# A change to a kernel

A Trainium2 kernel in Tile. Each change is traced through the code before it is run; then its result is given, and at the end why.

## The reference

~~~python
import jax, jax.numpy as jnp
from jax import lax
import numpy as np
D_MODEL = 2048
BATCH = 1
SEQ = 512
DEPTH = 1
D_HGRN = D_MODEL // 2
HGRN_HEAD_DIM = 128
HGRN_HEADS = D_HGRN // HGRN_HEAD_DIM
D_CONV = D_MODEL - D_HGRN
D_MIX = D_HGRN + D_CONV
CONV_WIDTH = 3
CHUNK = 64
D_FF = -(-8 * D_MODEL // (3 * 256)) * 256
EPS = 1e-6
SPLIT_SIZES = (D_HGRN, D_HGRN, D_HGRN, D_HGRN, D_HGRN, D_CONV, D_CONV, D_CONV)
D_IN_PROJ = sum(SPLIT_SIZES)
SPLIT_OFFSETS = [int(o) for o in np.cumsum(SPLIT_SIZES)[:-1]]
kernel_name = "bidir_hgrn2_shortconv_hybrid"
def _rmsnorm(x, w):
    x32 = x.astype(jnp.float32)
    y = x32 * lax.rsqrt(jnp.mean(x32 * x32, axis=-1, keepdims=True) + EPS)
    return (y * w.astype(jnp.float32)).astype(x.dtype)
def _lower_bounds(lb_param):
    c = jnp.cumsum(jax.nn.softmax(lb_param.astype(jnp.float32), axis=0), axis=0)
    return c - c[0:1]
def _chunk_recurrence(q, k, v, log_f):
    bsz, s, h, dk = q.shape
    dv = v.shape[-1]
    n = s // CHUNK
    def to_chunks(t):
        return t.reshape(bsz, n, CHUNK, h, t.shape[-1]).transpose(1, 0, 3, 2, 4)
    mask = jnp.tril(jnp.ones((CHUNK, CHUNK), dtype=bool))[:, :, None]
    def step(state, inp):
        qi, ki, vi, gi = inp
        b = jnp.cumsum(gi, axis=-2)
        o_inter = jnp.einsum('bhck,bhkv->bhcv', qi * jnp.exp(b), state)
        diff = b[..., :, None, :] - b[..., None, :, :]
        decay = jnp.exp(jnp.where(mask, diff, -jnp.inf))
        scores = jnp.einsum('bhtk,bhsk,bhtsk->bhts', qi, ki, decay)
        o_intra = jnp.einsum('bhts,bhsv->bhtv', scores, vi)
        b_last = b[..., -1:, :]
        new_state = state * jnp.exp(b_last)[..., 0, :, None] + jnp.einsum(
            'bhck,bhcv->bhkv', ki * jnp.exp(b_last - b), vi)
        return new_state, o_inter + o_intra
    state0 = jnp.zeros((bsz, h, dk, dv), jnp.float32)
    _, o = lax.scan(step, state0, (to_chunks(q), to_chunks(k), to_chunks(v), to_chunks(log_f)))
    return o.transpose(1, 0, 3, 2, 4).reshape(bsz, s, h, dv)
def _hgrn2_mixer(q_pre, fz_fwd, fz_bwd, i_pre, gate, lb_f, lb_b, norm_w):
    bsz, s, _ = q_pre.shape
    def heads(t):
        return t.reshape(bsz, s, HGRN_HEADS, HGRN_HEAD_DIM).astype(jnp.float32)
    q = jax.nn.silu(heads(q_pre))
    v = heads(i_pre)
    def gates(fz, lb):
        lb = lb.reshape(HGRN_HEADS, HGRN_HEAD_DIM)
        log_f = jnp.logaddexp(jnp.log(lb), jnp.log1p(-lb) + jax.nn.log_sigmoid(heads(fz)))
        return -jnp.expm1(log_f), log_f
    k_f, g_f = gates(fz_fwd, lb_f)
    k_b, g_b = gates(fz_bwd, lb_b)
    o_fwd = _chunk_recurrence(q, k_f, v, g_f)
    flip = lambda t: jnp.flip(t, axis=1)
    o_bwd = flip(_chunk_recurrence(flip(q), flip(k_b), flip(v), flip(g_b)))
    o = _rmsnorm(o_fwd + o_bwd, norm_w.reshape(HGRN_HEADS, HGRN_HEAD_DIM))
    o = o.reshape(bsz, s, D_HGRN) * jax.nn.silu(gate.astype(jnp.float32))
    return o.astype(q_pre.dtype)
def _short_conv_mixer(b_gate, c_gate, h, conv_w):
    u = c_gate * h
    rhs = conv_w[:, None, :].astype(u.dtype)
    y = lax.conv_general_dilated(u, rhs, window_strides=(1,), padding=((1, 1),),
                                 dimension_numbers=('NWC', 'WIO', 'NWC'),
                                 feature_group_count=D_CONV)
    return b_gate * y
def setup_inputs(seed: int = 0) -> dict:
    key = jax.random.key(seed)
    ks = jax.random.split(key, 12)
    f32 = jnp.float32
    nrm = lambda k, shape, fan_in: jax.random.normal(k, shape, f32) * (fan_in ** -0.5)
    return {
        "x": jax.random.normal(ks[0], (BATCH, SEQ, D_MODEL), f32),
        "attn_norm_w": 1.0 + 0.02 * jax.random.normal(ks[1], (DEPTH, D_MODEL), f32),
        "w_in": nrm(ks[2], (DEPTH, D_MODEL, D_IN_PROJ), D_MODEL),
        "lb_fwd": 0.1 * jax.random.normal(ks[3], (DEPTH, D_HGRN), f32),
        "lb_bwd": 0.1 * jax.random.normal(ks[4], (DEPTH, D_HGRN), f32),
        "hgrn_norm_w": 1.0 + 0.02 * jax.random.normal(ks[5], (DEPTH, D_HGRN), f32),
        "conv_w": nrm(ks[6], (DEPTH, CONV_WIDTH, D_CONV), CONV_WIDTH),
        "w_out": nrm(ks[7], (DEPTH, D_MIX, D_MODEL), D_MIX),
        "ffn_norm_w": 1.0 + 0.02 * jax.random.normal(ks[8], (DEPTH, D_MODEL), f32),
        "w_gate_up": nrm(ks[9], (DEPTH, D_MODEL, 2 * D_FF), D_MODEL),
        "w_down": nrm(ks[10], (DEPTH, D_FF, D_MODEL), D_FF),
        "final_norm_w": 1.0 + 0.02 * jax.random.normal(ks[11], (D_MODEL,), f32),
    }
def reference(x, attn_norm_w, w_in, lb_fwd, lb_bwd, hgrn_norm_w, conv_w, w_out,
              ffn_norm_w, w_gate_up, w_down, final_norm_w):
    lbs_f = _lower_bounds(lb_fwd)
    lbs_b = _lower_bounds(lb_bwd)
    for l in range(DEPTH):
        h = _rmsnorm(x, attn_norm_w[l])
        proj = jnp.einsum('bsd,de->bse', h, w_in[l])
        q_pre, fz_f, fz_b, i_pre, gate, b_gate, c_gate, h_conv = jnp.split(proj, SPLIT_OFFSETS, axis=-1)
        y_rec = _hgrn2_mixer(q_pre, fz_f, fz_b, i_pre, gate, lbs_f[l], lbs_b[l], hgrn_norm_w[l])
        y_conv = _short_conv_mixer(b_gate, c_gate, h_conv, conv_w[l])
        mixed = jnp.concatenate([y_rec, y_conv], axis=-1)
        x = x + jnp.einsum('bse,ed->bsd', mixed, w_out[l])
        h2 = _rmsnorm(x, ffn_norm_w[l])
        g, u = jnp.split(jnp.einsum('bsd,df->bsf', h2, w_gate_up[l]), 2, axis=-1)
        x = x + jnp.einsum('bsf,fd->bsd', jax.nn.silu(g) * u, w_down[l])
    return _rmsnorm(x, final_norm_w)
_drawn_inputs = setup_inputs
def setup_inputs(seed=0):
    import zlib
    import numpy as np
    out = dict(_drawn_inputs(seed))
    spreads = {}
    factors = {'hgrn_norm_w': 7.588, 'ffn_norm_w': 4.744, 'final_norm_w': 2.903}
    for name, (base, spread) in spreads.items():
        noise = np.random.default_rng([zlib.crc32(name.encode()), seed]).standard_normal(out[name].shape)
        drawn = base * np.exp(spread * noise) if base else spread * noise
        out[name] = __import__('jax').numpy.asarray(drawn.astype(out[name].dtype))
    for name, factor in factors.items():
        out[name] = (out[name] * factor).astype(out[name].dtype)
    return out
~~~

## The kernel

This version passes the check below. Parts that the changes do not touch are left out, as marked.

~~~python
import math
from contextlib import ExitStack
import concourse.bass as bass
import concourse.tile as tile
from concourse import mybir
F32 = mybir.dt.float32
F32R = mybir.dt.float32r
I32 = mybir.dt.int32
AF = mybir.ActivationFunctionType
ALU = mybir.AluOpType
PSUM = bass.MemoryType.PSUM
DRAM = bass.MemoryType.DRAM
P = 128
T = 512
DM = 2048
KT = DM // P
NH = 8
NCV = 8
CG = 3
DFF = 5632
FT = DFF // P
EPS = 1e-6
H = T // 2
QW = 8 * P
NJ = [8, 8, 6]
PDELAY, PRATE = 4, 4
PLAIN = [(), (1, 2, 4), (), ()]
RAWB, HLB = 4, 5
SPN, TPN, HPN = 39, 9, 19
C_ATT, C_LBF, C_LBB, C_HN, C_CV, C_FFN, C_FIN = 0, 16, 24, 32, 40, 64, 80
NSM = 96
def vap(t, off, dims):
    a = t[:]
    return bass.AP(a.tensor, a.offset + off, [list(a.ap[0])] + [list(d) for d in dims])
class K:
    def __init__(self, ctx, tc):
# ... lines 37 to 39 left out
        self.wp = self.pool(ctx, "wp", 3)
        self.dp = self.pool(ctx, "dp", 1, DRAM)
    def pool(self, ctx, name, bufs, space=None, **kw):
        if space is not None:
            kw["space"] = space
        return ctx.enter_context(self.tc.tile_pool(name=name, bufs=bufs, **kw))
    def nm(self, s):
        self.n += 1
        return f"{s}_{self.n}"
    def slot(self, dt=F32, pool=None):
        return (pool or self.tp).tile([P, T], dt, tag="s", name=self.nm("s"))
    def bank(self, tag):
        return self.ps.tile([P, T], F32, tag=tag, name=self.nm(tag), bufs=self.banks[tag])
    def constants(self, small):
# ... lines 54 to 58 left out
        nc.scalar.activation(warm, self.mhalf, AF.Sigmoid)
# ... lines 60 to 70 left out
    def rec_constants(self, pool):
# ... lines 72 to 74 left out
        for lb in range(7):
            if lb < 6:
                e = pool.tile([P, P], F32, tag="eq", name=f"eq{lb}", bufs=2)
# ... lines 78 to 82 left out
            self.masks.append(m)
# ... lines 84 to 91 left out
        rs = pool.tile([P, 16], F32, name="lb_r")
        nc.vector.reciprocal(out=rs, in_=ex)
        nc.vector.tensor_tensor(out=ex, in0=ex, in1=rs, op=ALU.mult)
# ... lines 95 to 99 left out
    def sub(self, out, a, b):
        self.nc.vector.tensor_tensor(out=out, in0=a, in1=b, op=ALU.subtract)
    def add(self, out, a, b):
        self.nc.vector.tensor_tensor(out=out, in0=a, in1=b, op=ALU.add)
    def mul(self, out, a, b):
        self.nc.vector.tensor_tensor(out=out, in0=a, in1=b, op=ALU.mult)
    def split(self, hi, lo, src):
        self.nc.scalar.copy(hi, src)
        self.sub(lo, src, hi.bitcast(F32))
    def split_scaled(self, hi, lo, src, w):
        self.nc.scalar.activation(hi, src, AF.Copy, scale=w)
        self.nc.vector.scalar_tensor_tensor(out=lo, in0=src, scalar=w, in1=hi.bitcast(F32),
                                            op0=ALU.mult, op1=ALU.subtract)
    def hl(self, src, w=None, pool=None):
        pool = pool or self.sp
        hi, lo = self.slot(F32R, pool), self.slot(F32R, pool)
        if w is None:
            self.split(hi, lo, src)
        else:
            self.split_scaled(hi, lo, src, w)
        return hi, lo
    def load(self, dram, n=DM, pieces=1):
        raw = self.wp.tile([P, DM], F32, tag="raw", name=self.nm("raw"), bufs=RAWB)
        c = n // pieces
        for i in range(pieces):
            s = slice(i * c, (i + 1) * c)
            self.nc.sync.dma_start(out=raw[:, s], in_=dram[:, s])
        return raw
    def wsplit(self, src, n=QW, pieces=1):
        hi = self.wp.tile([P, QW], F32R, tag="hi", name=self.nm("hi"), bufs=HLB)
        lo = self.wp.tile([P, QW], F32R, tag="lo", name=self.nm("lo"), bufs=HLB)
        c = n // pieces
        for i in range(pieces):
            s = slice(i * c, (i + 1) * c)
            self.split(hi[:, s], lo[:, s], src[:, s])
        return hi, lo
    def weights(self, dram, n=DM, pieces=1):
        raw = self.load(dram, n, pieces)
        p = max(1, pieces * QW // n)
        return [self.wsplit(raw[:, c:min(c + QW, n)], min(QW, n - c), p) for c in range(0, n, QW)]
    def mm3(self, out, ahi, alo, bhi, blo, start, stop, **kw):
        mm = self.nc.tensor.matmul
        mm(out, ahi, bhi, start=start, stop=False, **kw)
        mm(out, ahi, blo, start=False, stop=False, **kw)
        mm(out, alo, bhi, start=False, stop=stop, **kw)
    def gemm(self, ws, act, tick=None):
        ps = self.bank("g")
        n = len(act)
        for i, (k, (ah, al)) in enumerate(act):
# ... lines 149 to 155 stand in the diff
        nc = self.nc
        g = tn // P
        ps = self.bank("m")
        for i in range(g):
            nc.tensor.matmul(ps[:, i:i + 1], sq[:, i * P:(i + 1) * P], self.ones[:, 0:1],
                             start=True, stop=True)
        yield from self.rstd_sums(ps, n, tn, plus, over, fill)
    def rstd_sums(self, ps, n, tn=T, plus=None, over=None, fill=lambda n: None):
        nc = self.nc
        g = tn // P
        ms = self.const.tile([P, 4], F32, tag="rs_ms", name=self.nm("ms"), bufs=2)
        fill(3)
        if plus is not None:
            self.add(ms, ps[:, :g], plus)
        nc.vector.tensor_scalar(out=ms[:, :g], in0=ps[:, :g] if plus is None else ms, scalar1=1.0 / n, scalar2=EPS,
                                op0=ALU.mult, op1=ALU.add)
        rc = self.const.tile([P, 4], F32, tag="rs_rc", name=self.nm("rc"), bufs=2)
        nc.gpsimd.tensor_tensor(out=rc[:, :g], in0=ms[:, :g], in1=self.mhalf[:, :g], op=ALU.pow)
        if over is not None:
            nc.vector.reciprocal(out=ms[:, :g], in_=over[:, :g])
            self.mul(rc[:, :g], rc[:, :g], ms[:, :g])
        fill(2)
        diag = self.slot()
        nc.vector.tensor_tensor(
            out=vap(diag, 0, [[P, g], [1, P]]), in0=vap(self.ident, 0, [[0, g], [1, P]]),
            in1=vap(rc, 0, [[1, g], [0, P]]), op=ALU.mult)
        yield
        pb = self.bank("m")
        nc.tensor.matmul(pb[:, :tn], self.ones, diag[:, :tn], start=True, stop=True)
        yield rc, pb
    def stationary(self, Kt, B):
        kc = self.slot()
        self.nc.scalar.copy(vap(kc, 0, [[2 * B, T // (2 * B)], [B, 2], [1, B]]),
                            vap(Kt, 0, [[2 * B, T // (2 * B)], [T + B, 2], [1, B]]))
        return kc
    def recurrence(self, q, Kt, T1, V, res):
        nc = self.nc
        rp = self.rp
        Qt = rp.tile([P, 2, T], F32, tag="Q", name=self.nm("Q"))
        self.mul(Qt[:, 0, :], q, T1[:, 1, :])
        self.mul(Qt[:, 1, :], q, T1[:, 0, :])
        A = rp.tile([P, 4, T], F32, tag="A", name=self.nm("A"))
        kd = self.slot()
        self.add(kd, Kt[:, 0, :], Kt[:, 1, :])
        self.mul(kd, kd, q)
        kc = self.stationary(Kt, 1)
        yield
        yield
        dc = self.bank("m")
# ... lines 205 to 207 left out
        Ad = vap(A, 0, [[T + P, 4], [1, P]])
        self.mul(Ad, vap(self.ident, 0, [[0, 4], [1, P]]), vap(dc, 0, [[1, 4], [0, P]]))
        Tl, n = T1, T
        for lb in range(9):
            B = 1 << lb
            if B < P:
                ps = self.bank("r")
                for g in range(4):
                    dims = [[2 * B, P // (2 * B)], [T + B, 2], [1, B]]
                    nc.tensor.matmul(ps[:, g * P:(g + 1) * P], kc[:, g * P:(g + 1) * P],
                                     vap(Qt, g * P, dims), start=True, stop=True)
            elif B == P:
                ps = self.bank("r")
                for g in range(4):
                    d = g % 2
                    t = g ^ 1
                    nc.tensor.matmul(ps[:, g * P:(g + 1) * P], Kt[:, d, g * P:(g + 1) * P],
                                     Qt[:, 1 - d, t * P:(t + 1) * P], start=True, stop=True)
            else:
                for d in range(2):
                    ps = self.bank("r")
                    tq = 256 * (1 - d)
                    for j in range(2):
                        s = 2 * d + j
                        nc.tensor.matmul(ps[:, j * 256:(j + 1) * 256],
                                         Kt[:, d, s * P:(s + 1) * P],
                                         Qt[:, 1 - d, tq:tq + 256], start=True, stop=True)
                    nc.scalar.copy(A[:, 2 * d:2 * d + 2, tq:tq + 256],
                                   vap(ps, 0, [[256, 2], [1, 256]]))
                break
            np_ = T // (2 * B)
            kap = vap(Kt, 0, [[T + B, 2], [2 * B, np_], [1, B]])
            self.mul(kap, kap, vap(Tl, 1, [[n - 1, 2], [2, np_], [0, B]]))
            if 2 * B < P:
                kc = self.stationary(Kt, 2 * B)
            qb = vap(Qt, 0, [[2 * B, np_], [1, B]])
            self.mul(qb, qb, vap(Tl, n + 1, [[2, np_], [0, B]]))
            qf = vap(Qt, T + B, [[2 * B, np_], [1, B]])
            self.mul(qf, qf, vap(Tl, 0, [[2, np_], [0, B]]))
            if B < P:
                Tn = rp.tile([P, 2, n // 2], F32, tag=f"T{n // 2}", name=self.nm("T"))
                self.mul(Tn, vap(Tl, 0, [[n, 2], [2, n // 2]]), vap(Tl, 1, [[n, 2], [2, n // 2]]))
                Tl, n = Tn, n // 2
                nc.vector.copy_predicated(Ad, vap(self.masks[lb], 0, [[0, 4], [1, P]]),
                                          vap(ps, 0, [[P, 4], [1, P]]))
            else:
# ... lines 254 to 260 stand in the diff
        res.append(po)
def body(tc, xT, small, wi, wp, wo, wg, wd, out):
    with ExitStack() as ctx:
        k = K(ctx, tc)
        k.constants(small)
        k.sp = k.pool(ctx, "sp", SPN)
        k.tp = k.pool(ctx, "tp", TPN)
        k.ps = k.pool(ctx, "ps", 1, PSUM)
        k.banks = {"g": 4, "r": 3, "m": 1}
        x1d = k.dp.tile([KT, P, T], F32, name="x1d")
# ... lines 271 to 277 stand in the diff
        k.R = k.slot(pool=k.sp)
        k.rk = k.const.tile([P, 4], F32, name="rk")
        k.xsum = k.const.tile([P, 4], F32, name="xsum")
# ... lines 281 to 290 stand in the diff
        with tc.manual_schedule(engines=by_hand):
            ffn(k, forms, fd, rho, wg, wd, hfd, x1d, out)
def start(k, xT, wi, vd):
    nc = k.nc
    col = lambda i: k.sm[:, i:i + 1]
# ... lines 296 to 382 stand in the diff
    u, y = {}, {}
    first = []
    def gate(h, z):
        s = k.slot()
        nc.scalar.activation(s, z, AF.Sigmoid)
        yield
        k.mul(z, z, s)
        nc.sync.dma_start(out=gd[h], in_=z)
    def taps(j, h):
        k.mul(u[j], u[j], h)
        yield
        y[j] = h
        yield from conv(k, j, u.pop(j), h)
    def gated(j, b):
        m = y.pop(j)
        k.mul(m, m, b)
        nc.sync.dma_start(out=md[8 + j], in_=m)
        yield
        nc.scalar.activation(b, m, AF.Square)
        yield
        if first:
            k.add(k.ssum, k.ssum, b)
        else:
            nc.vector.tensor_copy(out=k.ssum, in_=b)
            first.append(j)
    make = []
    def unit(rows, done):
        make.append((lambda n=len(make): Proj(k, [wp[r] for r in rows], F, n > 1),
                     lambda unit, p: unit.post(p, done)))
    for c in range(CG):
        js = 2 * c, 2 * c + 1
        unit([33 + 3 * j for j in js], lambda i, z, js=js: u.update({js[i]: z}))
        unit([34 + 3 * j for j in js], lambda i, z, js=js: later.append(taps(js[i], z)))
        unit([32 + 3 * j for j in js], lambda i, z, js=js: later.append(gated(js[i], z)))
        for g in [(0,), (1,), (2, 3)][c]:
# ... lines 418 to 435 stand in the diff
                b12.append(k.slot())
                nc.sync.dma_start(out=vap(b12[-1], 0, [[H, 2], [1, H]]),
                                  in_=bass.AP(xT.tensor, xT.offset + j * P * T + H,
                                              [[T, P], [P * T, 2], [1, H]]))
        if i in (len(s.steps) - 4, len(s.steps) - 2):
            if not ws:
                raw = k.load(wp[0])
            c = len(ws) * QW
            ws.append(k.wsplit(raw[:, c:c + QW]))
    for j in range(8):
        k.split_scaled(hT[j][0][:, H:], hT[j][1][:, H:], b12[j // 2][:, (j % 2) * H:(j % 2 + 1) * H],
                       k.sm[:, C_ATT + j:C_ATT + j + 1])
    while later:
        if next(later[0], "end") == "end":
            later.pop(0)
    return ws
def heads(k, ctx, hT, w0, wi, wp, gd, vd, md):
    nc = k.nc
    rctx = ExitStack()
    k.rp = k.pool(rctx, "rp", 1, reuse_waits="tile")
    k.rec_constants(k.rp)
    col = lambda i: k.sm[:, i:i + 1]
# ... lines 458 to 470 stand in the diff
        for i, (kt, t) in enumerate((kt, t) for t in range(4) for kt in range(KT)):
            hi, lo = w[kt // 4]
            e = slice((kt % 4) * 256, (kt % 4 + 1) * 256)
# ... lines 474 to 481 stand in the diff
        for t, src in enumerate(srcs):
            v = k.rp.tile([P, 256], F32, tag="v", name=k.nm("v"), bufs=8)
            nc.scalar.activation(v, src, AF.Copy, scale=rk[:, t:t + 1])
# ... lines 485 to 503 stand in the diff
    def again():
        i = order[len(mhl)]
        if i in mixed:
            m = mixed[i]
        else:
            m = k.slot()
            nc.sync.dma_start(out=m, in_=md[i])
        mhl.append((i, k.hl(m, pool=k.hp if len(mhl) < 9 else None)))
    def keep(i, m):
        sq = k.slot()
        nc.scalar.activation(sq, m, AF.Square)
        k.add(ssum, ssum, sq)
        if i in order[-2:]:
            mixed[i] = m
        else:
            nc.sync.dma_start(out=md[i], in_=m)
    def head_rest(h, q, Kt, T1, vs):
        res = []
        yield from k.recurrence(q, Kt, T1, vs, res)
        g = k.slot()
        nc.sync.dma_start(out=g, in_=gd[h])
        o = k.slot()
        nc.scalar.copy(o, res[0])
        sq = k.slot()
        nc.scalar.activation(sq, o, AF.Square)
        yield
        for r in k.rstd_steps(sq, P):
            if r is None:
                yield
        k.mul(o, o, r[1])
# ... lines 534 to 555 stand in the diff
            nc.vector.tensor_scalar(out=T1[:, d, :], in0=T1[:, d, :],
                                    scalar1=k.omlb[:, c:c + 1], scalar2=k.lb[:, c:c + 1],
# ... lines 558 to 585 stand in the diff
def out_proj(k, xT, mhl, wo, x1d, fd):
    nc = k.nc
    F = {}
    spilled = ["t1", "t2", "b22", "t3"]
    def form(name, j, src):
        p = [p for p in FORMS if FORMS[p] == name][0]
        if p in PLAIN[0]:
            nc.sync.dma_start(out=fd[spilled.index(name), j, :, :H], in_=src)
            return
        f = k.slot(F32R, k.sp)
        k.split(f[:, :H], f[:, H:], src)
        if name in spilled:
            nc.sync.dma_start(out=fd[spilled.index(name), j], in_=f.bitcast(F32))
        else:
            F[name, j] = (f[:, :H], f[:, H:])
    steps = k.rstd_steps(k.ssum, DM, plus=k.xsum)
    next(steps)
    X = {}
    total = None
    for i in range(KT):
        j = i // 2
        e = j + 8 * (i % 2)
        ws = k.weights(wo[e])
        xs = k.slot()
        nc.sync.dma_start(out=xs, in_=xT[e])
        ps = k.gemm(ws, mhl)
        x1 = k.slot()
        k.add(x1, ps, xs)
        nc.sync.dma_start(out=x1d[e], in_=x1)
        if i == 0:
            total = k.slot()
            nc.scalar.activation(total, x1, AF.Square)
            rc, pb = next(steps)
            S = k.slot(pool=k.sp)
            nc.scalar.copy(S, pb)
        else:
            nc.scalar.activation(xs, x1, AF.Square)
            k.add(total, total, xs)
        x = k.slot()
# ... lines 625 to 627 left out
        if i % 2:
            b11, b12 = X[0][:, :H], X[0][:, H:]
            b21, b22 = X[1][:, :H], X[1][:, H:]
            form("b11", j, b11)
            form("b21", j, b21)
            form("b22", j, b22)
            k.sub(b11, b12, b11)
            form("t1", j, b11)
            k.sub(b12, b22, b12)
            form("t3", j, b12)
            k.sub(b22, b11, b22)
            form("t2", j, b22)
            k.add(b21, b21, b22)
            form("t4", j, b21)
    return F, k.rstd_steps(total, DM, over=rc)
ORDER = (1, 2, 4, 5, 6, 3, 7)
FORMS = {1: "b11", 2: "b21", 4: "t4", 5: "t1", 6: "t2", 3: "b22", 7: "t3"}
class Unit:
    def __init__(self, k, rows, F, dma=False, nj=8):
        self.k, self.rows, self.F, self.dma, self.nj = k, rows, F, dma, nj
    def load(self, row):
        n = self.nj * P
        r = self.k.load(self.rows[row], 2 * n)
        if row == 0:
            self.a11, self.a12 = r[:, :n], r[:, n:2 * n]
        else:
            self.a21, self.a22 = r[:, :n], r[:, n:2 * n]
            if self.dma:
                self.sum(self.a21, self.a22)
    def sum(self, out, a):
        if self.dma:
            self.k.nc.gpsimd.dma_start(out=out, in_=a, accum_op=ALU.add)
        else:
            self.k.add(out, out, a)
    def sums(self, p):
        k = self.k
        if p == 4 and not self.dma:
            self.sum(self.a21, self.a22)
        if p == 5:
            k.sub(self.a11, self.a11, self.a21)
        if p == (5 if self.dma else 6):
            self.sum(self.a12, self.a11)
        if p == (5 if self.dma else 3):
            self.sum(self.a22, self.a11)
    def wsplit(self, p):
        k, n = self.k, self.nj * P
        self.sums(p)
        src = getattr(self, {1: "a11", 2: "a12", 4: "a22", 5: "a21", 6: "a11", 3: "a12", 7: "a22"}[p])
        hi = k.wp.tile([P, QW], F32R, tag="hi", name=k.nm("hi"), bufs=HLB)[:, :n]
        k.nc.scalar.copy(hi, src)
        yield
        lo = k.wp.tile([P, QW], F32R, tag="lo", name=k.nm("lo"), bufs=HLB)[:, :n]
        k.sub(lo, src, hi.bitcast(F32))
        yield hi, lo
    def product(self, p, w):
        k = self.k
        bank = {1: "b", 2: "a", 3: "d", 4: "e", 5: "d", 6: "b", 7: "b"}[p]
        start = p in (1, 2, 4, 5)
        stop = p in (2, 3, 4, 7)
        if start:
            setattr(self, bank, k.bank("g" if bank in "bd" else "r"))
        ps = getattr(self, bank)
        for j in range(self.nj):
            s = slice(j * P, (j + 1) * P)
            bh, bl = self.F[FORMS[p], j]
            k.mm3(ps[:, :H], w[0][:, s], w[1][:, s], bh, bl, start and j == 0,
                  stop and j == self.nj - 1, skip_group_check=True)
    def post(self, p):
        k = self.k
        copy = k.nc.scalar.copy
        if p == 1:
            self.g, self.v = k.slot(), k.slot()
        g, v = self.g, self.v
        if p == 1:
            copy(g[:, :H], self.b[:, :H])
        elif p == 2:
            k.add(g[:, :H], g[:, :H], self.a[:, :H])
        elif p == 5:
            copy(v[:, :H], self.d[:, :H])
        elif p == 6:
            copy(g[:, H:], self.b[:, :H])
        elif p == 3:
            k.add(g[:, H:], g[:, H:], self.d[:, :H])
            self.s = k.slot()
        elif p == 7:
            copy(v[:, H:], self.b[:, :H])
# ... lines 714 to 718 left out
class Proj(Unit):
    def post(self, p, done):
        super().post(p)
        k = self.k
        if p == 3:
            k.mul(self.g, self.g, k.R)
            done(0, self.g)
# ... lines 726 to 747 left out
class Last(Unit):
    def post(self, p, x, y, done):
        k = self.k
        copy = k.nc.scalar.copy
# ... lines 752 to 771 left out
class Final(Last):
    order = (1, 2, 4, 6, 7, 5, 3)
    def sums(self, p):
# ... lines 775 to 780 left out
    def post(self, p, x, y, done):
        k = self.k
        copy = k.nc.scalar.copy
        lo, hi = slice(0, H), slice(H, T)
# ... lines 785 to 804 left out
class Stream:
    def __init__(self, k, make, zipped, last, begin=None):
        self.k, self.make, self.last, self.begin = k, make, last, begin
        self.units, self.splits, self.ws = {}, {}, {}
        steps = self.steps = []
        rest = []
        n = 0
        while n < len(make):
            group = [n, n + 1] if n in zipped else [n]
            s = [(m, p) for p in (ORDER if n < last else Final.order) for m in group]
            if len(group) == 1:
                steps += s[:2] + rest + s[2:5]
                rest = s[5:]
            else:
                steps += rest + s
                rest = []
# ... lines 821 to 825 left out
    def load(self, n, row):
        if row == 0:
            self.units[n] = self.make[n][0]()
        self.units[n].load(row)
    def wsplit(self, i):
        if 0 < i <= len(self.steps):
            n, p = self.steps[i - 1]
            self.ws[i - 1] = next(self.splits.pop(i - 1))
            if p in (3, 7) and n < len(self.make) - 2:
                self.load(n + 2, p // 7)
        if i < len(self.steps):
            n, p = self.steps[i]
            if self.begin:
                self.begin(n, p)
            self.splits[i] = self.units[n].wsplit(p)
            next(self.splits[i])
# ... lines 842 to 854 left out
def ffn(k, F, fd, rsteps, wg, wd, hfd, x1d, out):
    nc = k.nc
    L = HLB - 1
    order = [16 * b + j + nj * i for b, nj in enumerate(NJ) for j in range(nj) for i in range(2)]
    later = []
    first = []
    rho = []
    def form(b, j, name, src, op=None, *ab):
        if op:
            op(src, *ab)
        i = list(FORMS.values()).index(name)
        if list(FORMS)[i] in PLAIN[1 + b]:
            nc.sync.dma_start(out=hfd[b, j, i, :, :H], in_=src)
            return
        f = k.slot(F32R)
        nc.scalar.copy(f[:, :H], src)
        yield
        k.sub(f[:, H:], src, f[:, :H].bitcast(F32))
        nc.sync.dma_start(out=hfd[b, j, i], in_=f.bitcast(F32))
    def forms(b, j, h0, h1):
        b11, b12, b21, b22 = h0[:, :H], h0[:, H:], h1[:, :H], h1[:, H:]
        before = None
        for args in (("b11", b11), ("b21", b21), ("b22", b22), ("t1", b11, k.sub, b12, b11),
                     ("t3", b12, k.sub, b22, b12), ("t2", b22, k.sub, b11, b22),
                     ("t4", b21, k.add, b21, b22)):
            now = form(b, j, *args)
            next(now, None)
            if before:
                next(before, None)
            before = now
            yield
        next(before, None)
    def done(n):
# ... lines 888 to 894 left out
    sums = []
    def square(t, c):
        sq = k.slot()[:, c]
# ... lines 898 to 903 left out
    def finish(c, end):
        rs = k.rstd_steps(sums[0][:, c], DM, H, fill=fill)
        next(rs)
        yield
        _, pb = next(rs)
        if not end:
            R = k.slot()[:, :H]
# ... lines 911 to 927 left out
        for _ in range(n):
# ... lines 929 to 931 left out
    F = [F, {}, {}, {}]
# ... lines 933 to 935 left out
        make.append((lambda f=f, n=n: GateUp(k, (wg[f], wg[FT + f]), F[0], n > 3),
                     lambda u, p, n=n: u.post(p, rho[0] if rho else None, done(n))))
# ... lines 938 to 945 left out
        make.append((lambda d=d, kind=kind: kind(k, (wd[d, :, c], wd[d + 8, :, c]), F[3], d > 1, NJ[2]),
                     lambda u, p, d=d: u.post(p, x[d], y[d], lambda t, c: later.append(square(t, c)))))
# ... lines 948 to 959 left out
    def work():
        if later:
            if next(later[0], "end") == "end":
                later.pop(0)
# ... lines 964 to 966 left out
    def reload(phase, p, step):
        nj = 8 if phase == 0 else NJ[phase - 1]
        for j in range(nj):
            f = k.slot(F32R, pool=k.hp if p in (5, 6) or p == 3 and nj == 8 and j < HPN - 16 else k.sp)
            i = list(FORMS).index(p)
            src = fd[i - 3, j] if phase == 0 else hfd[phase - 1, j, i]
# ... lines 973 to 989 left out
    for i in s.run(L):
        n, p = steps[i]
        if i:
            while wait and wait[0][0] < i:
                reload(*wait.pop(0)[1:], i - 1)
# ... lines 995 to 1007 left out
        if i == 5:
            _, pb = next(rsteps)
            rho.append(k.slot(pool=k.sp))
            nc.scalar.copy(rho[0], pb)
        if n in ends:
            wait.append((i + (2 if p in (5, 6, 3) else 0), ends.index(n) + 1, p))
    while later:
        work()
    end = finish(slice(H, T), True)
# ... lines 1017 to 1020 left out
    for _ in end:
        pass
    assert not wait
def layout(x, attn_norm_w, w_in, lb_fwd, lb_bwd, hgrn_norm_w, conv_w, w_out, ffn_norm_w,
# ... lines 1025 to 1030 left out
    conv = np.asarray(conv_w)[0].reshape(3, 8, P).transpose(2, 1, 0).reshape(P, 24)
# ... lines 1032 to 1034 left out
    order = [t for h in range(NH) for t in (h, 8 + h, 16 + h)] + [*range(32, 40)]
    order += [t for j in range(NCV) for t in (40 + j, 48 + j, 56 + j)]
    wp = win[:, :, order, :].transpose(2, 1, 0, 3).reshape(56, P, DM)
    wi = w_in[:, 3072:4096].reshape(2, 8, P, 4, 256).transpose(3, 0, 2, 1, 4).reshape(4, 2, P, DM)
# ... lines 1039 to 1047 left out
def kernel(**inputs):
# ... lines 1049 to 1053 left out
    args = [nc.dram_tensor(n, a.shape, mybir.dt.from_np(a.dtype), kind="ExternalInput").ap()
            for n, a in arrays.items()]
    args.append(nc.dram_tensor("outT", (KT, P, T), F32, kind="ExternalOutput").ap())
# ... lines 1057 to 1059 left out
    got = r.results[0]["outT"]
    return np.ascontiguousarray(got.reshape(DM, T).T).reshape(1, T, DM)
~~~

## The check

Each version is built for the chip and then run in the instruction-level simulator with its race detector on. The run must end, and the outputs must be finite and agree with the reference within bounds. A version can fail by a data race, a semaphore race, a deadlock, NaN or inf, wrong values, a read of memory that it has not written, or a refusal by the build. The simulator fills memory that was never written with NaN and refuses most reads of bytes that still belong to an earlier tile. Tile gives a tile its slot at its first write; tiles of one tag take their slots in the order in which the code first writes them, while other ready work may be reordered; a deadlock over slots is found when the kernel is built.

## Change 1, to the kernel above

~~~diff
--- before.py
+++ after.py
@@ -149,7 +149,7 @@
             hi, lo = ws[k // 8]
             s = slice((k % 8) * P, (k % 8 + 1) * P)
             self.mm3(ps, hi[:, s], lo[:, s], ah, al, i == 0, i == n - 1)
-            if tick and i in (3, 7, 11, 15):
+            if tick:
                 tick()
         return ps
     def rstd_steps(self, sq, n, tn=T, plus=None, over=None, fill=lambda n: None):
@@ -254,7 +254,7 @@
                 nc.scalar.copy(vap(A, P, [[1280, 2], [384, 2], [1, P]]),
                                vap(ps, 0, [[256, 2], [128, 2], [1, P]]))
             yield
-        yield "free"
+        yield
         po = self.bank("r")
         for s in range(4):
             nc.tensor.matmul(po, V[s], A[:, s, :], start=(s == 0), stop=(s == 3))
@@ -271,7 +271,7 @@
         fd = k.dp.tile([4, 8, P, T], F32, name="fd")
         md = k.dp.tile([KT, P, T], F32, name="md")
         gd = k.dp.tile([NH, P, T], F32, name="gd")
-        vd = k.dp.tile([4, P, 256], F32, name="vd")
+        vd = k.dp.tile([8, P, 256], F32, name="vd")
         hfd = k.dp.tile([3, 8, 7, P, T], F32, name="hfd")
         E = mybir.EngineType
         by_hand = {E.PE, E.DVE, E.Activation}
@@ -281,10 +281,9 @@
         k.ssum = k.slot(pool=k.sp)
         with ExitStack() as hctx:
             k.hp = k.pool(hctx, "hp0", HPN)
-            with tc.manual_schedule(engines={E.PE}):
-                hT, F, sums = start(k, xT, wi, vd)
             with tc.manual_schedule(engines=by_hand):
-                ws = stream(k, hT, F, sums, xT, wp, gd, md)
+                hT, F, rest = start(k, xT, wi, vd)
+                ws = stream(k, hT, F, rest, xT, wp, gd, md)
         with tc.manual_schedule(engines={E.PE}):
             mhl = heads(k, ctx, hT, ws, wi, wp, gd, vd, md)
         forms, rho = out_proj(k, xT, mhl, wo, x1d, fd)
@@ -296,87 +295,116 @@
     neg = k.const.tile([P, 8], F32, name="neg")
     nc.vector.tensor_scalar_mul(out=neg, in0=k.sm[:, C_ATT + 8:C_ATT + 16], scalar1=-1.0)
     hT, F = {}, {}
-    raw = [k.wp.tile([P, DM], F32, tag="raw", name=k.nm("raw"), bufs=RAWB) for _ in range(2)]
-    w = [[k.wp.tile([P, QW], F32R, tag=t, name=k.nm(t), bufs=HLB) for t in ("hi", "lo")]
-         for _ in range(4)]
-    pss = [k.bank(t) for t in "rrrg"]
+    order = [j + 8 * i for j in range(8) for i in range(2)]
     sums = k.bank("m")
     squares = []
     def columns():
-        sq = squares.pop(0)
+        n, sq = squares.pop(0)
         for i in range(4):
             nc.tensor.matmul(sums[:, i:i + 1], sq[:, i * P:(i + 1) * P], k.ones[:, 0:1],
-                             start=columns.n == 0, stop=columns.n == 63, skip_group_check=True)
-            columns.n += 1
-    columns.n = 0
-    def form(name, j, src):
-        if name == "t3":
-            hi, lo = [a[:, H:] for a in hT[j]]
-        else:
-            n = 3 * j + len([n for n in ("t1", "t2", "t4") if (n, j) in F])
-            f = k.slot(F32R, k.hp if n < HPN else k.sp)
-            hi, lo = f[:, :H], f[:, H:]
-        k.split(hi, lo, src)
-        F[name, j] = hi, lo
+                             start=n + i == 0, stop=n == KT - 1, skip_group_check=True)
     def forms(j, xa, xb):
         w = col(C_ATT + 8 + j)
         stt = nc.vector.scalar_tensor_tensor
         b11, b12, b21, b22 = xa[:, :H], xa[:, H:], xb[:, :H], xb[:, H:]
         nc.scalar.activation(xa, xa, AF.Copy, scale=col(C_ATT + j))
+        yield
         k.sub(b11, b12, b11)
-        form("t1", j, b11)
         stt(out=b12, in0=b22, scalar=w, in1=b12, op0=ALU.mult, op1=ALU.subtract)
-        form("t3", j, b12)
         stt(out=b22, in0=b22, scalar=neg[:, j:j + 1], in1=b11, op0=ALU.mult, op1=ALU.add)
-        form("t2", j, b22)
         stt(out=b21, in0=b21, scalar=w, in1=b22, op0=ALU.mult, op1=ALU.add)
-        form("t4", j, b21)
+        yield
+        todo = []
+        for i, (name, src) in enumerate((("t1", b11), ("t2", b22), ("t4", b21), ("t3", b12))):
+            if name == "t3":
+                hi, lo = [a[:, H:] for a in hT[j]]
+            else:
+                f = k.slot(F32R, k.sp if 3 * j + i < 5 else k.hp)
+                hi, lo = f[:, :H], f[:, H:]
+            nc.scalar.copy(hi, src)
+            F[name, j] = hi, lo
+            todo.append((lo, src, hi.bitcast(F32)))
+        yield
+        for t in todo:
+            k.sub(*t)
+    later = []
+    def work(n):
+        for _ in range(n):
+            if later:
+                if next(later[0], "end") == "end":
+                    later.pop(0)
+    def values(pss, n, kt, w):
+        e = slice((kt % 4) * 256, (kt % 4 + 1) * 256)
+        for t in range(4):
+            s = slice(t * P, (t + 1) * P)
+            k.mm3(pss[t][:, :256], hT[kt][0][:, s], hT[kt][1][:, s], w[0][:, e], w[1][:, e],
+                  n == 0, n == KT - 1)
+    def store(pss, i):
+        for t in range(4):
+            if t % 2 == 0:
+                v = k.slot()
+            h = v[:, (t % 2) * 256:(t % 2 + 1) * 256]
+            nc.scalar.copy(h, pss[t][:, :256])
+            nc.sync.dma_start(out=vd[4 * i + t], in_=h)
+    raw = [k.wp.tile([P, DM], F32, tag="raw", name=k.nm("raw"), bufs=RAWB) for _ in range(2)]
+    w = [[k.wp.tile([P, QW], F32R, tag=t, name=k.nm(t), bufs=HLB) for t in ("hi", "lo")]
+         for _ in range(4)]
+    pss = [k.bank(t) for t in "rrrg"]
     xs = {}
-    order = [j + 8 * i for j in range(8) for i in range(2)]
     for n, kt in enumerate(order):
-        x = xs[kt] = k.slot()
+        x = xs[kt] = k.slot(pool=k.hp if kt % 8 < 6 else None)
         nc.sync.dma_start(out=x, in_=xT[kt])
-        q = kt // 4
+        q = w[kt // 4]
         if kt % 2 == 0:
             j = kt // 2
             s = slice((j % 4) * T, (j % 4 + 1) * T)
+            d = slice((j % 2) * T, (j % 2 + 1) * T)
             nc.sync.dma_start(out=raw[j // 4][:, s], in_=wi[0, j // 4, :, s])
         hT[kt] = k.hl(x, col(C_ATT + kt))
         if kt % 2 == 0:
-            d = slice((j % 2) * T, (j % 2 + 1) * T)
-            k.split(w[q][0][:, d], w[q][1][:, d], raw[j // 4][:, s])
+            k.split(q[0][:, d], q[1][:, d], raw[j // 4][:, s])
         sq = k.slot()
         nc.scalar.activation(sq, x, AF.Square)
-        squares.append(sq)
-        e = slice((kt % 4) * 256, (kt % 4 + 1) * 256)
-        for t in range(4):
-            s = slice(t * P, (t + 1) * P)
-            k.mm3(pss[t][:, :256], hT[kt][0][:, s], hT[kt][1][:, s], w[q][0][:, e], w[q][1][:, e],
-                  n == 0, n == KT - 1)
+        squares.append((n, sq))
+        work(1)
+        values(pss, n, kt, q)
         if n > 1:
             columns()
         if n % 2:
-            forms(n // 2, xs[kt - 8], xs[kt])
-    while squares:
-        columns()
-    for t in range(4):
-        if t % 2 == 0:
-            v = k.slot()
-        h = v[:, (t % 2) * 256:(t % 2 + 1) * 256]
-        nc.scalar.copy(h, pss[t][:, :256])
-        nc.sync.dma_start(out=vd[t], in_=h)
+            later.append(forms(n // 2, xs[kt - 8], xs[kt]))
+    raw = [k.load(wi[1, i], pieces=2) for i in range(2)]
+    wsplit = lambda c: k.wsplit(raw[c // 2][:, (c % 2) * QW:(c % 2 + 1) * QW])
+    first, pss = pss, [k.bank(t) for t in "gggr"]
+    w = [wsplit(0)]
+    for kt in range(KT):
+        if kt % 4 == 2 and kt < 12:
+            w.append(wsplit(kt // 4 + 1))
+        if kt == 1:
+            store(first, 0)
+            nc.vector.tensor_copy(out=k.xsum, in_=sums[:, :4])
+            rs = k.rstd_sums(sums, DM)
+            next(rs)
+        work(2)
+        values(pss, kt, kt, w[kt // 4])
+        if squares:
+            columns()
+        if kt == 8:
+            rc, pb = next(rs)
+            nc.scalar.copy(k.R, pb)
+            nc.vector.tensor_copy(out=k.rk, in_=rc)
     for j in range(8):
         F["b11", j] = [a[:, :H] for a in hT[j]]
         F["b21", j] = [a[:, :H] for a in hT[j + 8]]
         F["b22", j] = [a[:, H:] for a in hT[j + 8]]
-    return hT, F, sums
+    assert not later
+    return hT, F, lambda: store(pss, 1)
 def conv(k, j, u, y):
     w = [k.sm[:, C_CV + 3 * j + i:C_CV + 3 * j + i + 1] for i in range(3)]
     k.nc.vector.tensor_scalar_mul(out=y, in0=u, scalar1=w[1])
     for a, c, i in ((y[:, 1:], u[:, :T - 1], 0), (y[:, :T - 1], u[:, 1:], 2)):
         yield
         k.nc.vector.scalar_tensor_tensor(out=a, in0=c, scalar=w[i], in1=a, op0=ALU.mult, op1=ALU.add)
-def stream(k, hT, F, sums, xT, wp, gd, md):
+def stream(k, hT, F, rest, xT, wp, gd, md):
     nc = k.nc
     L = HLB - 1
     later = []
@@ -418,18 +446,13 @@
             unit([24 + 2 * g + i for i in range(2)],
                  lambda i, z, g=g: later.append(gate(2 * g + i, z)))
     s = Stream(k, make, [], len(make))
-    rs = k.rstd_sums(sums, DM)
-    nc.vector.tensor_copy(out=k.xsum, in_=sums[:, :4])
-    next(rs)
     ws = []
     for i in s.run(L):
         if later:
             if next(later[0], "end") == "end":
                 later.pop(0)
-        if i == 3:
-            rc, pb = next(rs)
-            nc.scalar.copy(k.R, pb)
-            nc.vector.tensor_copy(out=k.rk, in_=rc)
+        if i == 0:
+            rest()
         if i == len(s.steps) - 6:
             b12 = []
             for j in range(0, 8, 2):
@@ -458,13 +481,15 @@
     R, rk, ssum = k.R, k.rk, k.ssum
     act = [(kt, hT[kt]) for kt in [*range(8, KT), *range(8)]]
     pending = []
-    free = []
+    count = []
     def tick():
-        if pending:
-            got = next(pending[0], "end")
-            if got == "end":
-                pending.pop(0)
-            free.append(got)
+        if pending and next(pending[0], "end") == "end":
+            pending.pop(0)
+    def segment():
+        done, n = count
+        count[0] += 1
+        for _ in range(14 * (done + 1) // n - 14 * done // n):
+            tick()
     def values_mm(w):
         two = [k.bank("g") for _ in range(2)]
         outs = [two[t // 2][:, (t % 2) * 256:(t % 2 + 1) * 256] for t in range(4)]
@@ -474,8 +499,8 @@
             s = slice(t * P, (t + 1) * P)
             k.mm3(outs[t], hT[kt][0][:, s], hT[kt][1][:, s], hi[:, e], lo[:, e],
                   kt == 0, kt == KT - 1)
-            if i % 8 == 7:
-                tick()
+            if i % 2:
+                segment()
         return outs
     def values(srcs):
         vs = []
@@ -485,19 +510,13 @@
             vs.append(v)
         return vs
     def proj_mm(i):
-        return k.gemm(w0 if i == 0 else k.weights(wp[i]), act, tick=tick)
+        return k.gemm(w0 if i == 0 else k.weights(wp[i]), act, tick=segment)
     def evac(ps, pool=None):
         z = k.slot(pool=pool)
         k.mul(z, ps, R)
         return z
     def proj(i, pool=None):
         return evac(proj_mm(i), pool)
-    stored = []
-    for t in range(4):
-        v = k.rp.tile([P, 256], F32, tag="v", name=k.nm("v"), bufs=8)
-        nc.sync.dma_start(out=v, in_=vd[t])
-        stored.append(v)
-    V = values(stored)
     mixed = {}
     mhl = []
     order = [*range(7), *range(8, 8 + 2 * CG), 7, *range(8 + 2 * CG, KT)]
@@ -534,22 +553,31 @@
         nc.vector.scalar_tensor_tensor(out=o, in0=o, scalar=col(C_HN + h), in1=g,
                                        op0=ALU.mult, op1=ALU.mult)
         keep(h, o)
-    for h in range(NH):
-        hh = (h % 2) * P
-        vs = [v[:, hh:hh + P] for v in V]
-        q = proj(3 * h, k.sp)
+    V = {}
+    def v(i):
+        if i < 2:
+            srcs = []
+            for t in range(4):
+                v = k.rp.tile([P, 256], F32, tag="v", name=k.nm("v"), bufs=8)
+                nc.sync.dma_start(out=v, in_=vd[4 * i + t])
+                srcs.append(v)
+        else:
+            srcs = values_mm([x for j in range(2) for x in k.weights(wi[i, j])])
+        V[i] = values(srcs)
+    Q, C = {}, {}
+    def q(h):
+        z = Q[h] = proj(3 * h, k.sp)
         s = k.slot()
-        nc.scalar.activation(s, q, AF.Sigmoid)
-        k.mul(q, q, s)
+        nc.scalar.activation(s, z, AF.Sigmoid)
+        k.mul(z, z, s)
+    def fb(h):
         z0 = proj(3 * h + 1)
-        if h:
-            while "free" not in free:
-                tick()
-        free.clear()
+        z1 = proj(3 * h + 2)
+        while pending:
+            tick()
         Kt = k.rp.tile([P, 2, T], F32, tag="K", name=k.nm("K"))
         T1 = k.rp.tile([P, 2, T], F32, tag="T512", name=k.nm("T1"))
-        for d in range(2):
-            z = z0 if d == 0 else proj(3 * h + 2)
+        for d, z in enumerate((z0, z1)):
             c = d * 8 + h
             nc.scalar.activation(T1[:, d, :], z, AF.Sigmoid)
             nc.scalar.activation(Kt[:, d, :], z, AF.Sigmoid, scale=-1.0)
@@ -558,28 +586,39 @@
                                     op0=ALU.mult, op1=ALU.add)
             nc.vector.tensor_scalar_mul(out=Kt[:, d, :], in0=Kt[:, d, :],
                                         scalar1=k.omlb[:, c:c + 1])
-        pending.append(head_rest(h, q, Kt, T1, vs))
-        if len(pending) == 1:
-            tick()
-        if h % 2 == 1 and h < NH - 1:
-            w = [x for j in range(2) for x in k.weights(wi[(h + 1) // 2, j])]
-            V = values(values_mm(w))
-    for j in range(2 * CG, NCV):
-        b = proj(32 + 3 * j)
-        cg = proj(32 + 3 * j + 1)
-        if j == NCV - 1:
+        vs = [v[:, h % 2 * P:(h % 2 + 1) * P] for v in V[h // 2]]
+        pending.append(head_rest(h, Q.pop(h), Kt, T1, vs))
+    def c(i):
+        j = i // 3 + 2 * CG
+        C[i % 3] = proj(32 + 6 * CG + i, k.sp if i == 0 else None)
+        if i % 3 == 2:
+            b, u, hc = C[0], C[1], C[2]
+            k.mul(u, u, hc)
+            y = k.slot(pool=k.sp if j == NCV - 1 else None)
+            for _ in conv(k, j, u, y):
+                pass
+            k.mul(y, y, b)
+            keep(8 + j, y)
+    size = {q: 16, v: 32, fb: 32, c: 16}
+    windows = [[(v, 0), (v, 1), (q, 0), (fb, 0)],
+               [(q, 1), (q, 2), (fb, 1)],
+               [(q, 3), (q, 4), (fb, 2)],
+               [(v, 2), (fb, 3)],
+               [(q, 5), (q, 6), (fb, 4)],
+               [(v, 3), (fb, 5)],
+               [(q, 7), (fb, 6)],
+               [(c, 0), (fb, 7)],
+               [(c, 1), (c, 2), (c, 3)],
+               [(c, 4), (c, 5)]]
+    for n, window in enumerate(windows):
+        count[:] = 0, sum(size[f] for f, i in window if f is not v or i > 1)
+        for f, i in window:
+            f(i)
+        if n == 8:
             while pending:
                 tick()
             rctx.close()
             k.hp = k.pool(ctx, "hp", HPN, reuse_waits="tile")
-        hc = proj(32 + 3 * j + 2)
-        u = k.slot()
-        k.mul(u, cg, hc)
-        y = k.slot(pool=k.sp if j == NCV - 1 else None)
-        for _ in conv(k, j, u, y):
-            pass
-        k.mul(y, y, b)
-        keep(8 + j, y)
     while len(mhl) < KT:
         again()
     return mhl
~~~

### Trace

1. The hunks in order.
 - `gemm`: `tick()` runs after each of the 16 contraction tiles instead of four of them.
 - `recurrence`: `yield "free"` becomes a plain `yield`.
 - `vd`: from 4 to 8 DRAM blocks of [P, 256].
 - `body`: `start` runs under `by_hand` (PE, DVE, Activation in code order) and its third result is now a closure.
 - `start`: `forms` becomes a generator driven by `work`. x tiles move partly to `hp`. A second value product over `wi[1]` uses banks "gggr", and the rstd chain moves in here. `columns` gets new start/stop flags.
 - `stream`: the rstd chain is removed and `rest()` runs at i == 0.
 - `heads` (several hunks): `segment` replaces the free-list ticks. V[0] and V[1] are read from `vd`. The head loop becomes the table `windows` with functions q, fb, v, c.

2. `gemm` and `segment`. `act` has 16 entries, so a projection gives 16 calls. `values_mm` has 64 trips and calls on odd i, giving 32. `size = {q: 16, v: 32, fb: 32, c: 16}` agrees, and `f is not v or i > 1` drops the two loads from DRAM. Window 0 totals 16 + 32 = 48. Over a window, 14·(done+1)//n − 14·done//n sums to 14. Any steps left over are drained by `while pending: tick()` in `fb`. This replaces the "free" test: K and T512 are written only after the previous head is finished.

3. `vd` indexing. `store(pss, i)` writes `vd[4 * i + t]` for i = 0, 1, so indices are 0 to 7, within 8. `v(0)` and `v(1)` read the same indices. The blocks themselves are all written before they are read.

4. PSUM in `start`. The first set takes r, r, r, g, `sums` takes m, and the second set takes g, g, g, r. Tag r has 3 banks, so the second set's last tile waits for a first-set r tile. On PE this wait is met at kt = 0, t = 3. The release comes from `nc.scalar.copy(h, pss[t][:, :256])` in `store(first, 0)`, written at kt == 1. Do the two wait on each other? Activation's earlier work is the `wsplit(0)` copy and form copies, whose inputs do not come from the kt = 0 products. The copy itself needs only first-loop products, already ahead on PE. No cycle. Tag g: one plus three fills all 4.

5. Weight slots. `w` fills 4 of 5 hi/lo slots, and `wsplit(0)` takes the fifth. `kt % 4 == 2 and kt < 12` hits kt = 2, 6, 10, giving w[1], w[2], w[3] before kt = 4, 8, 12. Their slots come from first-loop tiles whose last reader is ahead on PE. Closed.

6. The driver of `forms`. Each generator takes four `next` calls. One call per trip from n = 2 gives: j=0 on n = 2..5, j=1 on 6..9, j=2 on 10..13, j=3 segments one and two on 14, 15. Then two calls per kt: j=3 ends at kt 0, j=4 runs at kt 1-2, j=5 at 3-4, j=6 at 5-6, j=7 at 7-8. `assert not later` holds.

7. Slots of `hp` (19). Twelve x tiles and 19 forms pass through (24 forms, the first five in `sp`). After j=3, 12 + 7 = 19 are in use. j=4 at kt 2 needs three; x tiles of j = 0 and 1 are finished. j=7 needs the last of the twelve, x of j=5, finished at kt 4. Closed. `sp` holds R, ssum, 32 hT slots and 5 forms: 39, exactly SPN.

8. The accumulator `sums`. Start is true only for n = 0, i = 0; the other columns find clear bits and overwrite, as the Trainium skill's PSUM page describes for groups sharing a bank. But is every square in before the read? The first loop appends 16 squares, and `if n > 1: columns()` runs for n = 2..15, popping 14 (numbers 0 to 13). At kt = 0 of the second loop, `if squares: columns()` pops number 14. At kt = 1 the code reaches `nc.vector.tensor_copy(out=k.xsum, in_=sums[:, :4])` and `next(rs)` before that trip's `columns()`, which pops number 15. Tile follows program order of accesses, so the reads come first and the last matmul is held behind them.

9. Effect of step 8. `rstd_sums` divides by n = 2048 a sum lacking the squares of xT[15], the last 128 rows. For unit normal x the sum is about 15/16 of the true one, so `k.R` and `k.rk` come out about 3 percent high. R multiplies q, f, b, gate and conv projections; `y_conv` carries three such factors, about 10 percent. The scale from `xsum` in `out_proj` is undone by `over=rc`, but R is not undone anywhere printed. The values are finite and wrong.

10. The second value product reads `hT[kt]`. Are those bytes still h? In `forms`, `if name == "t3": hi, lo = [a[:, H:] for a in hT[j]]` and `nc.scalar.copy(hi, src)` overwrite columns 256 to 511 of hT[j] for j = 0..7. The old code did so only after the one product it computed there, and `stream` restores the halves near its end with `k.split_scaled(hT[j][0][:, H:], ...)`.

11. Timing of step 10. j=0 overwrites hT[0] at n = 4. The second loop reads hT[0] at kt = 0 with s = 256:384 and 384:512 for t = 2, 3. j=3's copy is in `work(2)` at kt 0, read at kt 3. j=4's copy is at kt 2, read at kt 4. j=5's is at kt 4, read at kt 5. j=6's copy is at kt 6: kt 5 runs its first two segments and kt 6 the third, before `values(pss, 6, ...)`. j=7's third segment falls at kt 8, after `values` at kt 7, so only hT[7] survives. Hence hT[0] to hT[6] hold t3 = h22 − h12 in the second half when multiplied by plain `wi[1]` columns.

12. Effect of step 11. `wi` is a plain reshape and transpose of `w_in[:, 3072:4096]`, and `values` in `heads` only scales by `rk`; nothing compensates. Tokens 256 to 511 of V[1], used by heads 2 and 3, have seven of sixteen contraction blocks wrong. Tile orders these accesses by its dependency tracking, so this is no race and no stale read, just a wrong operand. The later RMS norm of `o` does not restore direction.

13. `rest` and the bank chain m. `pb` takes bank m at kt == 8 after the reads and the last `columns`, so it is free. `rest()` runs at i == 0 and releases the g and r tiles by Activation copies. The body of `Stream.run` is left out, so its exact place is not judged; one g bank is free from `first[3]`.

14. Tag "v" with 8 buffers in `heads`. Raw 0 (4) and V[0] (4) fill it; raw 1 takes raw 0's slots; V[1] must wait for V[0], which heads 0 and 1 release. Is that a cycle? Only PE is held by hand there, and the PE work of heads 0 and 1 does not need V[1]. Head 2 comes after. V[2] takes raw 1's slots. Closed.

15. Conv windows. `32 + 6 * CG + i` gives 50 to 55, as 32 + 3j did for j = 6, 7, and C[0], C[1], C[2] are b, c, h. `rctx.close()` comes at n == 8 after draining, before c(4). Closed.

16. Weighing. Bank and slot chains close. Two faults stand on every schedule: V[1] from overwritten halves of hT, and the norm lacking the last square tile. Both give finite values, far beyond what a kernel built on hi/lo split products would be allowed. The forecast is a run that ends with a mismatch against the reference, the hT overwrite being the larger error.

Verdict before the run: it gives wrong values (chance of passing: 2 in 100).

### Result

The version gave wrong values.

~~~text
output 0 (1, 512, 2048): relative error 5.795e-01 (under 2e-2 is asked for); farthest at (0, 297, 1289): 7.1574320793151855 for -6.487959861755371
~~~

## Trying a fix

Steps 8 to 12 found both faults. Relative error 5.795e-01 peaks at (0, 297, 1289), token 297, among tokens 256 to 511 of step 11; step 8's missing square adds its scale error. The repair tried here delays each `t3` past its hT tile's second-product use and finishes `columns()` before the norm.

~~~diff
--- before.py
+++ after.py
@@ -322,6 +322,9 @@
                 f = k.slot(F32R, k.sp if 3 * j + i < 5 else k.hp)
                 hi, lo = f[:, :H], f[:, H:]
+            F[name, j] = hi, lo
+            if name == "t3":
+                held.append((hi, lo, src))
+                continue
             nc.scalar.copy(hi, src)
-            F[name, j] = hi, lo
             todo.append((lo, src, hi.bitcast(F32)))
         yield
@@ -329,4 +332,5 @@
             k.sub(*t)
     later = []
+    held = []
     def work(n):
         for _ in range(n):
@@ -387,5 +391,7 @@
         work(2)
         values(pss, kt, kt, w[kt // 4])
-        if squares:
+        if kt and held:
+            k.split(*held.pop(0))
+        while squares:
             columns()
         if kt == 8:
~~~

Trips kt = 1 to 8 split t3 of j = 0 to 7, each after the product read that hT tile. Skipping kt = 0 keeps Activation from waiting on PE before `store(first, 0)` frees bank r. Held x tiles leave `hp` at 17 before j=7 and 19 with it, so it fits. Both remaining squares enter `sums` at kt = 0. The left-out code could still hide a value fault, but the slot chains close. Chance of passing: 88 in 100.

The patched version passed the check.

The run confirms that both faults together are gone; it tested neither hunk alone, and the patched version was not run on a chip. The patch cures them and keeps both value products. It gives up the early `t3` splits, so x tiles stay live longer. The squares could also be drained before the second loop. The forecast's "17 before j=7" is false: 17 holds after j=6 at kt 6; x of j=5 then frees, leaving 16 before j=7.

## Why change 1 failed

The deciding rule is Tile's: a read takes what the writes before it in program order left in the tile. It settles both faults. Before the change, each `hT` tile had its only product in `start` ahead of `forms`, and `while squares: columns()` stood ahead of the norm. Nothing in the rule rests on the simulator, so a chip would compute wrong values too.

The trace in hindsight. The forecast was right. Steps 10 to 12 decided the larger fault as it was judged, and steps 8 and 9 a second one; these hold on recount, and the patched version passed with both mended.

The claim in step 9 that `over=rc` undoes the `xsum` scale rests partly on left-out lines of `out_proj`. Step 13 leaves the place of `rest()` open because `Stream.run` is left out. The sentence in step 7 that 19 tiles of `hp` are in use after j=3 is false: 19 have been handed out by then, but the x tiles of j = 0 to 3 are finished, which leaves 11 live. The chain closes all the same.

The failing and the patched version both reached the output comparison, so the slot and bank chains of steps 4, 5, 7 and 14 did not deadlock. The runs do not show how much of the error each fault gives.

To carry over. When a second pass is added over tiles that are reused in place, list each in-place write by loop trip and compare it with the new pass's read of the same tile. When a deferred accumulation is read early, count the pops done before the read.
